# A change to a kernel

A Trainium2 kernel in raw Bass. Each change is traced through the code before it is run; then its result is given, and at the end why.

## The inputs

From the reference program:

~~~python
D_MODEL = 1024
BATCH = 1
SEQ = 128
DEPTH = 2
DEC_BATCH = 1
DEC_SEQ = 512
PAST_LEN = 128
GRID_W = 64
D_MIX = D_MODEL
D_ATTN = D_MIX // 2
D_CONV = D_MIX - D_ATTN
N_HEADS = 4
HEAD_DIM = D_ATTN // (2 * N_HEADS)
V_DIM = 2 * HEAD_DIM
CONV_W = 3
D_FF = 2816
ROPE_BASE = 10000.0
EPS = 1e-6
Q_BLOCK = 128
N_MOD = 6
D_IN = 3 * D_ATTN + 3 * D_CONV
SPLITS = (D_ATTN, 2 * D_ATTN, 3 * D_ATTN, 3 * D_ATTN + D_CONV, 3 * D_ATTN + 2 * D_CONV)
kernel_name = 'hybrid_diffattn_shortconv_dit_step'
_drawn_inputs = setup_inputs
def setup_inputs(seed: int = 0) -> dict:
    key = jax.random.key(seed)
    ks = jax.random.split(key, 24)
    f32 = jnp.float32
    nrm = lambda k, shape, s: jax.random.normal(k, shape, f32) * s
    return {
        'x_prompt': nrm(ks[0], (BATCH, SEQ, D_MODEL), 1.0),
        'x_sample': nrm(ks[1], (DEC_BATCH, DEC_SEQ, D_MODEL), 1.0),
        'cache_k': nrm(ks[2], (DEC_BATCH, DEPTH, PAST_LEN, N_HEADS, 2, HEAD_DIM), 1.0),
        'cache_v': nrm(ks[3], (DEC_BATCH, DEPTH, PAST_LEN, N_HEADS, V_DIM), 1.0),
        'c': nrm(ks[4], (DEC_BATCH, D_MODEL), 1.0),
        'c_ctx': nrm(ks[5], (D_MODEL,), 1.0),
        'w_mod': nrm(ks[6], (DEPTH, D_MODEL, N_MOD * D_MODEL), D_MODEL ** -0.5),
        'b_mod': nrm(ks[7], (DEPTH, N_MOD * D_MODEL), 0.02),
        'norm1_g': 1.0 + nrm(ks[8], (DEPTH, D_MODEL), 0.02),
        'w_in': nrm(ks[9], (DEPTH, D_MODEL, D_IN), D_MODEL ** -0.5),
        'q_norm_g': 1.0 + nrm(ks[10], (DEPTH, HEAD_DIM), 0.02),
        'k_norm_g': 1.0 + nrm(ks[11], (DEPTH, HEAD_DIM), 0.02),
        'lambda_q1': nrm(ks[12], (DEPTH, HEAD_DIM), 0.1),
        'lambda_k1': nrm(ks[13], (DEPTH, HEAD_DIM), 0.1),
        'lambda_q2': nrm(ks[14], (DEPTH, HEAD_DIM), 0.1),
        'lambda_k2': nrm(ks[15], (DEPTH, HEAD_DIM), 0.1),
        'subln_g': 1.0 + nrm(ks[16], (DEPTH, V_DIM), 0.02),
        'conv_w': nrm(ks[17], (DEPTH, CONV_W, D_CONV), CONV_W ** -0.5),
        'conv_norm_g': 1.0 + nrm(ks[18], (DEPTH, D_CONV), 0.02),
        'w_out': nrm(ks[19], (DEPTH, D_MIX, D_MODEL), D_MIX ** -0.5),
        'norm2_g': 1.0 + nrm(ks[20], (DEPTH, D_MODEL), 0.02),
        'w_up': nrm(ks[21], (DEPTH, D_MODEL, 2 * D_FF), D_MODEL ** -0.5),
        'ffn_conv_w': nrm(ks[22], (DEPTH, CONV_W, 2 * D_FF), CONV_W ** -0.5),
        'w_down': nrm(ks[23], (DEPTH, D_FF, D_MODEL), D_FF ** -0.5),
    }
def setup_inputs(seed=0):
    import zlib
    import numpy as np
    out = dict(_drawn_inputs(seed))
    spreads = {}
    factors = {'norm1_g': 2.932,
     'q_norm_g': 8.0,
     'lambda_q1': 3.171,
     'lambda_q2': 4.166,
     'lambda_k2': 5.615,
     'subln_g': 6.35,
     'conv_norm_g': 5.401,
     'norm2_g': 3.163}
    for name, (base, spread) in spreads.items():
        noise = np.random.default_rng([zlib.crc32(name.encode()), seed]).standard_normal(out[name].shape)
        drawn = base * np.exp(spread * noise) if base else spread * noise
        out[name] = __import__('jax').numpy.asarray(drawn.astype(out[name].dtype))
    for name, factor in factors.items():
        out[name] = (out[name] * factor).astype(out[name].dtype)
    return out
~~~

## The kernel

This version passes the check below. Parts that the changes do not touch are left out, as marked.

~~~python
import math
from contextlib import ExitStack
import concourse.bass as bass
import numpy as np
from concourse import mybir
F32 = mybir.dt.float32
F32R = mybir.dt.float32r
ALU = mybir.AluOpType
ACT = mybir.ActivationFunctionType
AX = mybir.AxisListType
ds = bass.ds
P = 128
D = 1024
KT = D // P
DEPTH = 2
SEQ, DEC, PAST = 128, 512, 128
NH, HD, VD = 4, 64, 128
D_ATTN = D_CONV = 512
FF = 2816
NMOD = 6
# ... lines 21 to 23 left out
T = 644
HALF = T // 2
C_PROMPT, C_SAMPLE = 1, 130
TOK_TILES = [C_PROMPT] + [C_SAMPLE + P * i for i in range(DEC // P)]
NT = len(TOK_TILES)
PIECES = [(C_PROMPT, SEQ, 0, C_PROMPT, 0), (C_SAMPLE, HALF - C_SAMPLE, 0, C_SAMPLE, 1),
# ... lines 30 to 32 left out
B_RMS = [(5, 6), (5, 6), (3, 4)]
B_SUM, C_SUM = 6, 400
N_KEY = PAST + DEC
TILE_SEQ = [0] + [1] * (DEC // P)
K_PROMPT, K_PAST, K_SAMPLE = 0, SEQ, SEQ + PAST
UC = 256
SLOT = KT * UC
QC, KH = 512, KT // 2
# ... lines 41 to 46 left out
CHUNKS = [6, 6, 5, 5]
CH0 = [0, 6, 12, 17]
S_LAYER = N_GATE - N_CLASSIC
FIRST = 1
HELD = CLASSIC[1]
BLK = KH * P
DW = 2 * P
MOD_PRE = 8
MOD_LAYER = 24
MOD_RING = MOD_LAYER - 8
RAW_SLOT = (N_SPLIT + MOD_RING) // 2
RAW_PRE = 0
MOD_PRE_G, MOD_LAYER_G = MOD_PRE // 2, MOD_LAYER // 2
NORM1, MIXN = 2 * KT, 2 * 4
NORMED = NORM1 + MIXN
# ... lines 62 to 67 stand in the diff
    split = [("split", n) for n in range(N_SPLIT)]
    order = split[0:4]
# ... lines 70 to 93 left out
def down_banks(c, m):
    last = bank_set(s_gates(c)[-1])
# ... lines 96 to 124 left out
OT_BANKS = [2, 3, 4, 0, 1]
MOD_BANK = 7
# ... lines 127 to 132 stand in the diff
                norm2_g, w_up, ffn_conv_w, w_down, ident_in, rope_in, y_prompt, y_sample, new_k, new_v):
    ctx = ExitStack()
    with ctx:
        def sb(name, shape, dt=F32, scope=None):
            return (scope or ctx).enter_context(nc.sbuf_tensor(name, shape, dt))
        def sem(name):
            return ctx.enter_context(nc.semaphore(name))
        x = sb("x", [P, KT, T])
        raw_all = sb("raw_all", [P, 9 * BLK])
# ... lines 142 to 144 left out
        w_hi = sb("w_hi", [P, 2, SLOT], F32R)
        w_lo = sb("w_lo", [P, 2, SLOT], F32R)
# ... lines 147 to 154 left out
        junk = sb("junk", [P, VD])
        rope = sb("rope", [P, 2, 4, HD])
        vecs = sb("vecs", [P, DEPTH, V_N])
        modv = sb("modv", [P, NMOD, KT, 2])
        gain = sb("gain", [P, KT, 2])
        cT = sb("cT", [P, KT, QUAD])
        mod_row = sb("mod_row", [P, 2 * UC])
        qkg = sb("qkg", [P, 2, DEPTH, HD])
        neglam = sb("neglam", [P, DEPTH])
        lam_s = sb("lam_s", [P, 4])
        eps = sb("eps", [P, 1])
# ... lines 166 to 179 left out
        h_hi = sb("h_hi", [P, KT, T], F32R, scope=mix)
        h_lo = sb("h_lo", [P, KT, T], F32R, scope=mix)
# ... lines 182 to 185 left out
        rope_q = sb("rope_q", [P, 2, 2, 4, HD], scope=mix)
# ... lines 187 to 193 left out
        hn = sb("hn", [P, 4, T], scope=norm)
# ... lines 195 to 229 left out
        hfull = sb("hfull", [P, KT, T], scope=plain)
# ... lines 231 to 233 left out
        ps = ctx.enter_context(nc.psum_tensor("ps", [P, 8, 512], F32))
# ... lines 235 to 238 left out
        raw = raw_all[:, 0:2 * SLOT].rearrange("p (b n) -> p b n", b=2)
# ... lines 240 to 246 left out
        raw_full = [sem("raw_full0"), sem("raw_full1")]
        pre_full = [sem("pre_full%d" % u) for u in range(MOD_PRE)]
        hi_done = [sem("hi_done0"), sem("hi_done1")]
        split_full = [sem("split_full0"), sem("split_full1")]
        unit_done = [sem("unit_done0"), sem("unit_done1")]
        mod_used = sem("mod_used")
        row_read, modT_full, mod_ready = sem("row_read"), sem("modT_full"), sem("mod_ready")
        c_in, small_in, rows_in, rope_full, xp_in, kv_in, out_done = (
            sem(s) for s in ("c_in", "small_in", "rows_in", "rope_full", "xp_in", "kv_in", "out_done"))
        part_in = [sem("part_in0"), sem("part_in1")]
        part_hi, part_lo = sem("part_hi"), sem("part_lo")
# ... lines 258 to 268 left out
        diag_ready, rb_full = sem("diag_ready"), sem("rb_full")
        tmp_ready, hh_ready, h_ready = sem("tmp_ready"), sem("hh_ready"), sem("h_ready")
# ... lines 271 to 280 left out
        out_full = sem("out_full")
        xr_ready, hh2_ready, h2_ready, tsum_ready, thi_ready, t_ready = (
# ... lines 283 to 289 stand in the diff
        up_lo = [sem("up_lo%d" % i) for i in range(4)]
# ... lines 291 to 315 left out
        def _(sp):
# ... lines 317 to 352 left out
            for l in range(DEPTH):
                def free_of_split(n):
                    sp.wait_ge(split_full[n % 2], usable(l, n))
                def free_of_mod(k):
                    sp.wait_ge(mod_used, l * MOD_LAYER + (MOD_PRE + k))
# ... lines 358 to 384 left out
                def gap_second():
                    sp.wait_ge(mix_ready, MIXN * (l + 1))
                    for i in range(2):
                        layer, unit = mod_source(2 * GAP_A[l] + 2 + i)
                        sp.dma_start(mod_x[:, i, :].rearrange("p (t n) -> p t n", n=UC),
                                     w_mod_v[:, layer * KT:(layer + 1) * KT, unit * UC:(unit + 1) * UC]
                                     ).then_inc(modx_full, 16)
                if l:
                    sp.wait_ge(dn_lo[1], dq(l - 1, len(CHUNKS) - 1, 3) + 1)
                    split_unit(1)
                for r in range(2, len(ORDER[l])):
                    before, j = ORDER[l][r - 2]
                    if l or r not in (3, 4):
                        free_of_split(j) if before == "split" else free_of_mod(j + 1)
                    kind, n = ORDER[l][r]
                    if l == 0 and r == 3:
                        sp.wait_ge(mod_used, 6)
                        first_mods(0, (0, 1))
                    elif l == 0 and r == 4:
                        sp.wait_ge(mod_used, 8)
# ... lines 405 to 466 left out
                def down_block(c, q):
                    last = s_gates(c)[-1]
                    if q == 0:
                        sp.wait_ge(up_lo[1], su(l, last) + 1)
                        for b in (2, 4, 5):
                            sp.wait_ge(sum_full[b], summed(l, last))
                    elif q == 1:
                        sp.wait_ge(up_lo[3], su(l, last) + 1)
                    else:
                        sp.wait_ge(dn_lo[q % 2], dq(l, c, q - 2) + 1)
                    k0 = l * (FF // P) + CH0[c]
                    sp.dma_start(raw[:, q % 2, 0:CHUNKS[c] * DW].rearrange("p (t n) -> p t n", n=DW),
                                 w_down_v[:, k0:k0 + CHUNKS[c], q * DW:(q + 1) * DW]).then_inc(dn_full[q % 2], 16)
# ... lines 480 to 497 left out
        def _(pool):
# ... lines 499 to 506 left out
                pool.dma_start(vrow[0:3 * V_FT - P, l, 2, :], fr[P:3 * V_FT, :]).then_inc(rows_in, 16)
# ... lines 508 to 513 stand in the diff
                if l:
                    pool.wait_ge(stat_full, 3 * l + 1)
# ... lines 516 to 519 left out
                pool.wait_ge(mod_used, MOD_LAYER * l + MOD_PRE + 4)
# ... lines 521 to 525 left out
                def add_block(dst, src, which):
                    pool.dma_start(raw_f[:, BLK * dst:BLK * (dst + 1)], raw_f[:, BLK * src:BLK * (src + 1)],
                                   accum_op=ALU.add).then_inc(sum_full[which], 16)
# ... lines 529 to 532 left out
                    add_block(b, a22, 1)
                pool.wait_ge(hi_done[1], l * SPLIT_SLOT + (G_U + 1) // 2 + 1)
# ... lines 535 to 540 stand in the diff
                    pool.wait_ge(blk_full[2], loaded(l, g, 2))
                    add_block(2, s1_block(g), 2)
# ... lines 543 to 561 left out
        def _(pe):
            mm = nc.tensor.matmul
            def gemm(out, b, kt, width, col, mov_hi, mov_lo):
                wh = w_hi[:, b, 0:kt * width].rearrange("p (t n) -> p t n", n=width)
                wl = w_lo[:, b, 0:kt * width].rearrange("p (t n) -> p t n", n=width)
                for k in range(kt):
                    mm(out, wh[:, k, col:col + P], mov_hi(k), start=k == 0, stop=False)
                    mm(out, wh[:, k, col:col + P], mov_lo(k), start=False, stop=False)
                    ins = mm(out, wl[:, k, col:col + P], mov_hi(k), start=False, stop=k == kt - 1)
                return ins
            def mod_sum(l, h, u, b, landed_at):
                if b == "x" or b == "t":
                    pe.wait_ge(modx_full if b == "x" else modt_full, 32 * (l + 1))
                    wu = (mod_x if b == "x" else mod_t)[:, u, :].rearrange("p (t n) -> p t n", n=UC)
                    if b == "t" and u == 0:
                        pe.wait_ge(mod_ready, MOD_LAYER_G * l + h + MOD_PRE_G)
# ... lines 578 to 584 stand in the diff
                        pe.wait_ge(mod_ready, h)
                    pe.wait_ge(pre_full[h + 4 * u], 32)
                    wu = pre_unit(h + 4 * u).rearrange("p (t n) -> p t n", n=UC)
                else:
                    pe.wait_ge(raw_full[b], landed_at)
                    wu = raw[:, b, :].rearrange("p (t n) -> p t n", n=UC)
                    if u == 0:
                        pe.wait_ge(mod_ready, MOD_LAYER_G * l + h + MOD_PRE_G)
# ... lines 593 to 599 stand in the diff
                if l is None:
# ... lines 601 to 613 stand in the diff
                        c0 = C_SUM + NT * last + t
                        ins = mm(ps[:, B_SUM, c0:c0 + 1], part[:, TOK_TILES[t]:TOK_TILES[t] + P], ones[:, 0:1],
                                 start=True, stop=True)
                ins.then_inc(stat_full, 1)
            def spread(l, which, t0=0, t1=NT):
                for t, off, n, h, p0 in TILE_CUTS:
                    if not t0 <= t < t1:
                        continue
                    if off == 0:
                        pe.wait_ge(diag_ready, 3 * NT * l + (NT * which + t + 1))
                    ins = mm(ps[:, B_RMS[which][h], p0:p0 + n], ones[:, :], diag[:, t * P + off:t * P + off + n],
                             start=True, stop=True)
                    if off + n == P:
                        ins.then_inc(rb_full, 1)
# ... lines 628 to 670 left out
            mm(ps[:, 1, 0:256], ones[0:1, :], brow[0:1, 512:768], start=True, stop=True)
            mm(ps[:, 0, :], ones[0:1, :], brow[0:1, 0:512], start=True, stop=True).then_inc(setup_full, 1)
            pe.wait_ge(cT_ready, 1)
            for u in range(2):
                mod_sum(None, 0, u, None, None)
            pe.wait_ge(rows_copied, 1)
            spread(0, 0, 0, 3)
            mod_turn(None, 0)
# ... lines 679 to 686 stand in the diff
                    wl = w_lo[:, b, :].rearrange("p (t n) -> p t n", n=QC)
                    mm(ps[:, t, :], h_hi[:, k, col:col + P], wh[:, i, :], start=k == 0, stop=False)
                    mm(ps[:, t, :], h_hi[:, k, col:col + P], wl[:, i, :], start=False, stop=False)
                    return mm(ps[:, t, :], h_lo[:, k, col:col + P], wh[:, i, :], start=False, stop=k == KT - 1)
# ... lines 691 to 697 left out
                def normed(k, t):
                    pe.wait_ge(h_ready, NORM1 * l + 2 * k + (2 if t else 1))
# ... lines 700 to 706 left out
                def first_pair_sum(h):
                    for u in range(2):
                        mod_sum(l, h, u, "q", None)
                if l == 0:
                    pe.wait_ge(part_lo, 1)
                    for k in range(KT - 2):
                        if k == 2:
                            pe.wait_ge(split_full[0], usable(l, 0))
                        elif k == KH:
                            pe.wait_ge(split_full[1], usable(l, 1))
# ... lines 717 to 725 left out
                    for t0, t1 in ((0, 3), (3, NT)):
                        for k in range(KT - 2, KT):
                            for t in range(t0, t1):
# ... lines 729 to 732 left out
                                if k == KT - 2 and t == 1:
                                    first_pair_sum(0)
                        if t0 == 0:
                            mod_turn(l, 0)
                    first_pair_sum(1)
                else:
                    pe.wait_ge(split_full[0], usable(l, 0))
# ... lines 740 to 752 stand in the diff
                            normed(k, t)
                            ins = qkv_step(1, t, k - KH)
                            if k == KT - 1:
# ... lines 756 to 762 stand in the diff
                ins.then_inc(qkT_full, 1)
                for p in range(1, 3):
                    pe.wait_ge(split_full[0], l * SPLIT_SLOT + 2 + p)
# ... lines 766 to 778 left out
                    pe.wait_ge(split_full[1], l * SPLIT_SLOT + 2 + p)
# ... lines 780 to 782 left out
                def conv_half(i):
                    n = C_U + i // 4
                    b, tile, h = n % 2, (i % 4) // 2, i % 2
                    if i % 4 == 0:
                        pe.wait_ge(split_full[b], usable(l, n))
# ... lines 788 to 797 left out
                def qk_scores(i):
# ... lines 799 to 803 left out
                    for s in range(2):
                        if t == 0:
                            parts, k0 = [(0, SEQ)], K_PROMPT
                        else:
                            parts, k0 = ([(512, N_KEY), (0, 512)], [(384, N_KEY), (0, 384)])[s], K_PAST
# ... lines 809 to 947 left out
                def product(b, part, bank, first):
                    out = ps[:, bank, 0:HALF]
                    hh, hl, slot = (hc_hi, hc_lo, part) if part < T1 else (ht_hi, ht_lo, part - T1)
                    for k in range(KH):
                        c0 = BLK * b + P * k
# ... lines 953 to 1048 left out
        def _(act):
            A = nc.scalar.activation
            def rows(l, h):
                if l is None:
                    act.wait_ge(mod_used, 2 * h + 2)
                    if h:
# ... lines 1055 to 1061 stand in the diff
            act.wait_ge(const_ready, 2)
            small = []
# ... lines 1064 to 1074 left out
            A(crow[:, :], crow[:, :], ACT.Silu).then_inc(silu_c, 1)
# ... lines 1076 to 1086 left out
            def rms_of(l, which, scale):
                act.wait_ge(sum_ready, 3 * l + (1 + which))
                A(rms5[:, :], rms5[:, :], ACT.Sqrt, bias=eps[:, :], scale=scale).then_inc(rms_ready, 1)
            rms_of(0, 0, 1.0 / D)
            def split_hi_of(l, n, i=None, size=SLOT):
# ... lines 1092 to 1096 left out
                A(w_hi[:, b, 0:size], raw[:, b, 0:size], ACT.Copy).then_inc(hi_done[b], 1)
            def part_split_hi(s):
                act.wait_ge(part_in[s], 16)
                A(w_hi[:, 0, s * 2 * QC:(s + 1) * 2 * QC], raw[:, 0, s * 2 * QC:(s + 1) * 2 * QC], ACT.Copy
                  ).then_inc(hi_done[0] if s else part_hi, 1)
# ... lines 1102 to 1105 left out
            A(lamb[:, :, :, :].rearrange("p a l n -> p (a l n)"), ps[:, 0, :], ACT.Copy).then_inc(rows_copied, 1)
            rows(None, 0)
            part_split_hi(0)
            for l in range(DEPTH):
                def split_hi(n, i=None, size=SLOT):
                    split_hi_of(l, n, i, size)
                def rms(which, scale):
                    rms_of(l, which, scale)
                def norm_hi(k):
                    for s, (c0, n) in enumerate(((C_PROMPT, SEQ), (C_SAMPLE, DEC))):
                        act.wait_ge(tmp_ready, NORMED * l + 2 * k + s + 1)
                        A(h_hi[:, k, c0:c0 + n], hn[:, k % 4, c0:c0 + n], ACT.Identity,
# ... lines 1118 to 1123 stand in the diff
                        part_split_hi(1)
                        rows(None, 1)
                        act.wait_ge(lam_ready, 1)
                        A(lam_s[:, :], lam_s[:, :], ACT.Exp).then_inc(lam_exp, 1)
                        A(junk[:, 0:1], eps[:, :], ACT.Sqrt)
                    elif l == 0 and k == 3:
                        split_hi(1)
                        rows(None, 2)
                    elif l == 0 and k == 5:
# ... lines 1133 to 1140 stand in the diff
                def qk_copy(n):
                    bank = 5 if n == 0 else 6 - (n - 1) % NT % 2
                    if n == 0:
                        dst = kT[:, :, K_PAST:K_PAST + P]
                    elif n <= NT:
                        dst = qT[:, :, (n - 1) * P:n * P]
                    else:
                        t = n - 1 - NT
                        c0 = K_PROMPT if t == 0 else K_SAMPLE + (t - 1) * P
                        dst = kT[:, :, c0:c0 + P]
                    act.wait_ge(qkT_full, 11 * l + (n + 1))
                    A(dst, ps[:, bank, :].rearrange("p (s n) -> p s n", n=P), ACT.Copy).then_inc(qkT_read, 1)
                def item(p, t):
# ... lines 1154 to 1161 left out
                    A(qraw[:, n % 2, :], ps[:, t, :], ACT.Copy).then_inc(qkv_read, 1)
# ... lines 1163 to 1167 left out
                for p in range(3):
                    for t in range(NT):
                        if t == NT - 1 and p:
                            rows(l, 2 * p)
                        if p:
                            qk_copy(1 + (p - 1) * NT + t)
                    if p:
                        split_hi(2 * p + 2)
# ... lines 1176 to 1182 stand in the diff
                        if t == NT - 1:
                            split_hi(2 * p + 3)
# ... lines 1185 to 1191 left out
                        A(v[:, t + (t > 0), :], ps[:, t, :], ACT.Copy).then_inc(v_ready, 1)
                for i in range(HALVES):
                    unit, tile, h = i // 4, (i % 4) // 2, i % 2
                    if unit % 3 == 0:
# ... lines 1196 to 1201 left out
                        A(cgb[:, tile, h * HALF:(h + 1) * HALF], ps[:, h, 0:HALF], ACT.Copy).then_inc(cg_read, 1)
                    if 1 <= i < ROUNDS + 1:
                        w = P if (i - 1) % NT == 0 else N_KEY
                        act.wait_ge(aT_full, ROUNDS * l + i)
                        A(aT[:, 0:w], probsT[:, 0:w], ACT.Copy).then_inc(aT_ready, 1)
# ... lines 1207 to 1219 left out
                    if 2 <= i < ROUNDS + 2:
# ... lines 1221 to 1225 left out
                        if r == ROUNDS - 1:
                            act.drain()
                            A(ssq_o[:, :], ssq_o[:, :], ACT.Sqrt, bias=eps[:, :], scale=1.0 / VD
                              ).then_inc(orms_ready, 1)
                for t in range(NT):
                    c0 = TOK_TILES[t]
# ... lines 1232 to 1237 left out
                for h in range(2):
                    for k in range(4):
                        act.wait_ge(tmp_ready, NORMED * l + (NORM1 + 4 * h + k + 1))
# ... lines 1241 to 1243 left out
                        ins.then_inc(hh_ready, 1)
# ... lines 1245 to 1249 left out
                for n in range(4):
                    square(2 * n)
                    if l < LAST:
                        rows(l, 6 + n)
                    square(2 * n + 1)
                    if n < 3:
# ... lines 1256 to 1269 stand in the diff
                    h_full(k)
                    h_high(k)
                    if k == 4:
                        act.wait_ge(modT_full, MOD_LAYER_G * l + (MOD_PRE_G + GAP_A[l] + 1))
                        rows(l, GAP_A[l] + 1)
                def combo_hi(part, kh, h, order):
                    act.wait_ge(tsum_ready, 4 * l + order)
                    A(t_part(part, 0), hfv[:, KH * kh:KH * (kh + 1), h, :], ACT.Copy).then_inc(thi_ready, 1)
# ... lines 1278 to 1295 left out
                def centre(g, s):
# ... lines 1297 to 1305 left out
                    A(cen[:, s, :], u[:, s, :], ACT.Copy, scale=vecs[:, l, w:w + 1]).then_inc(cen_ready, 1)
                def silu(g):
                    act.wait_ge(taps_ready, 2 * (N_GATE * l + g) + 1)
                    A(cen[:, 0, :], cen[:, 0, :], ACT.Silu).then_inc(silu_ready, 1)
# ... lines 1310 to 1365 left out
                for c in range(len(CHUNKS)):
# ... lines 1367 to 1396 left out
                    last = CH0[c] + CHUNKS[c] - 1
# ... lines 1398 to 1429 left out
        def _(dve):
# ... lines 1431 to 1441 left out
            def mod_post(l, h):
                dve.wait_ge(modT_full, MOD_LAYER_G * l + (MOD_PRE_G + h + 1))
                vec = (h // 2 + 2) % NMOD
                c0 = vec * KT + 4 * (h % 2)
# ... lines 1446 to 1475 left out
            for k in range(KT):
# ... lines 1477 to 1484 left out
                elif k == KT - 2:
                    dve.wait_ge(halves_ready, 1)
                    V.tensor_tensor(rms5[:, :], rms5[:, :], rms5b[:, :], ALU.add).then_inc(sum_ready, 1)
            dve.wait_ge(setup_full, 2)
            V.tensor_copy(vecs[:, 0, :], ps[:, 5, 0:V_N])
            def reciprocals_of(l, which):
                if l or which:
                    dve.wait_ge(stat_full, 3 * l + (1 + which))
                    V.tensor_reduce(rms5[:, :], ps[:, B_SUM, C_SUM:C_SUM + 2 * NT].rearrange(
                        "p (a t) -> p t a", a=2), axis=AX.X, op=ALU.add).then_inc(sum_ready, 1)
                dve.wait_ge(rms_ready, 3 * l + (1 + which))
                V.reciprocal(rms5[:, :], rms5[:, :])
                dve.drain()
# ... lines 1498 to 1501 left out
            def split_lo_of(l, n, i=None, size=SLOT):
                b = n % 2
                dve.wait_ge(hi_done[b], at(l * SPLIT_SLOT + (n // 2 + 1), i))
                V.tensor_tensor(w_lo[:, b, 0:size], raw[:, b, 0:size], w_hi[:, b, 0:size].bitcast(F32),
                                ALU.subtract).then_inc(split_full[b], 1)
# ... lines 1507 to 1513 left out
            dve.drain()
# ... lines 1515 to 1517 left out
            for l in range(DEPTH):
                def split_lo(n, i=None, size=SLOT):
                    split_lo_of(l, n, i, size)
                def gains(vec, gain_col, k0=0, k1=KT):
                    V.scalar_tensor_tensor(out=gain[:, k0:k1, :], in0=modv[:, vec + 1, k0:k1, :], scalar=1.0,
                                           in1=vecs[:, l, gain_col + k0:gain_col + k1].unsqueeze(2).broadcast_to(
# ... lines 1524 to 1534 stand in the diff
                        if i < k1:
                            if i >= 4:
                                dve.wait_ge(h_ready, NORM1 * l + 2 * (i - 3))
                            for c0, n, h, p0, s in PIECES:
                                ins = V.scalar_tensor_tensor(
                                    out=hn[:, i % 4, c0:c0 + n], in0=x[:, i, c0:c0 + n], scalar=gain[:, i, s:s + 1],
# ... lines 1541 to 1548 stand in the diff
                                dve.wait_ge(hh_ready, NORMED * l + 2 * k + s + 1)
                                V.scalar_tensor_tensor(
                                    out=h_lo[:, k, c0:c0 + n], in0=hn[:, k % 4, c0:c0 + n],
# ... lines 1552 to 1557 stand in the diff
                            V.memset(buf[:, :, a:e].bitcast(F32), 0.0)
                    dve.drain()
                if l:
                    clear_pads()
                    gains(0, V_N1)
                    dve.drain()
                    reciprocals(0)
# ... lines 1565 to 1570 stand in the diff
                        if k:
                            first_post(k // 2)
# ... lines 1573 to 1581 stand in the diff
                    dve.wait_ge(lam_exp, 1)
                    V.tensor_tensor(neglam[:, :], lam_s[:, DEPTH:2 * DEPTH], lam_s[:, 0:DEPTH], ALU.subtract)
# ... lines 1584 to 1604 stand in the diff
                    dve.wait_ge(qsq_ready, 2 * NT * l + (n + 1))
                    V.tensor_reduce(st8[:, n % 2, :], groups(sq[:, 0:D_ATTN]), axis=AX.X, op=ALU.add
                                    ).then_inc(qsum_ready, 1)
                for p in range(3):
                    if p:
                        split_lo(2 * p + 2)
# ... lines 1611 to 1618 stand in the diff
                        if t == NT - 1 and p:
# ... lines 1620 to 1626 left out
                        dve.drain()
                        V.tensor_tensor(groups(q), groups(q),
                                        st8[:, n % 2, :].unsqueeze(2).broadcast_to([P, 8, HD]), ALU.mult)
                        dve.drain()
# ... lines 1631 to 1639 left out
                        for m in range(2):
                            def member(ap, m):
                                return ap.rearrange("p (a m n) -> p a m n", m=2, n=16)[:, :, m, :]
# ... lines 1643 to 1645 left out
                        dve.drain()
                        V.tensor_tensor(qn[:, t, :], rt[:, 0, :], rt[:, 1, :], ALU.add).then_inc(qk_ready, 1)
# ... lines 1648 to 1719 left out
                for t in range(NT):
                    c0 = TOK_TILES[t]
# ... lines 1722 to 1849 left out
                def c11(g):
                    n = su(l, g)
                    dve.wait_ge(prod_done, 7 * n + 4)
                    dve.wait_ge(s1_ready, n + 1)
                    V.tensor_tensor(ub[:, 0, 0:HALF], ps[:, BANKS[bank_set(g)][2], 0:HALF], s1[:, :], ALU.add
                                    ).then_inc(c11_ready, 1)
                def c22(g):
                    n = su(l, g)
                    dve.wait_ge(prod_done, 7 * n + 5)
                    dve.wait_ge(p5_ready, n + 1)
                    V.scalar_tensor_tensor(out=ub[:, 1, HALF:T], in0=ps[:, BANKS[bank_set(g)][0], 0:HALF],
                                           scalar=-1.0, in1=p5[:, :], op0=ALU.mult, op1=ALU.subtract
                                           ).then_inc(c22_ready, 1)
# ... lines 1863 to 1871 left out
                V.tensor_tensor(h11, h11, h12, ALU.subtract).then_inc(tsum_ready, 1)
                V.tensor_tensor(h12, h22, h12, ALU.subtract).then_inc(tsum_ready, 1)
                dve.drain()
# ... lines 1875 to 1886 left out
                for c in range(len(CHUNKS)):
                    for g in s_gates(c):
# ... lines 1889 to 1895 left out
                        elif prev is not None:
                            first_taps(prev)
                            last_taps(prev)
                        if g == FIRST:
                            combo_lo(T4, h21, 4)
# ... lines 1901 to 1912 stand in the diff
                            up_split_lo(nxt, 2)
# ... lines 1914 to 1916 left out
                    last = CH0[c] + CHUNKS[c] - 1
                    first_taps(last)
                    last_taps(last)
# ... lines 1920 to 1988 left out
~~~

## The check

Each version is built for the chip and then run in the instruction-level simulator with its race detector on. The run must end, and the outputs must be finite and agree with the reference within bounds. A version can fail by a data race, a semaphore race, a deadlock, NaN or inf, wrong values, a read of memory that it has not written, or a refusal by the build. The simulator fills memory that was never written with NaN and refuses most reads of bytes that still belong to an earlier tile.

## Change 1, to the kernel above

~~~diff
--- before.py
+++ after.py
@@ -62,6 +62,7 @@
 LAG = 3
 QUAD = 32
 LAST = DEPTH - 1
+POOL_FULL = 2
 GAP_A = [10] * LAST + [6]
 def load_order(l):
     mod = [("mod", j) for j in range(MOD_LAYER)]
@@ -127,6 +128,8 @@
 PRE_SLOT = {0: 0, 4: 2, 1: 1, 5: 3, 2: 4, 6: 5, 3: 6, 7: 7}
 def mod_bank(l, h):
     return 2 if l is not None and h == GAP_A[l] + 1 else MOD_BANK
+def sum_bank(l, h):
+    return 4 if l and h == 1 else mod_bank(l, h)
 LAM_INIT = [0.8 - 0.6 * math.exp(-0.3 * i) for i in range(DEPTH)]
 def hybrid_step(nc, x_prompt, x_sample, cache_k, cache_v, c_sample, c_ctx, w_mod, b_mod, norm1_g, w_in, q_norm_g,
                 k_norm_g, lambda_q1, lambda_k1, lambda_q2, lambda_k2, subln_g, conv_w, conv_norm_g, w_out,
@@ -283,7 +286,7 @@
             sem(s) for s in ("xr_ready", "hh2_ready", "h2_ready", "tsum_ready", "thi_ready", "t_ready"))
         modq_full, v_in = [sem("modq_full%d" % u) for u in range(4)], sem("v_in")
         modx_full, modt_full = sem("modx_full"), sem("modt_full")
-        hf_ready, tap0_ready = sem("hf_ready"), sem("tap0_ready")
+        hf_ready, hp_ready, tap0_ready = sem("hf_ready"), sem("hp_ready"), sem("tap0_ready")
         blk_full = [sem("blk_full%d" % b) for b in range(9)]
         sum_full = {b: sem("sum_full%d" % b) for b in (1, 2, 4, 5)}
         up_hi = [sem("up_hi%d" % i) for i in range(4)]
@@ -508,6 +511,9 @@
             for i, src in enumerate((lambda_q1, lambda_k1, lambda_q2, lambda_k2, q_norm_g, k_norm_g)):
                 pool.dma_start(brow[0:1, i * P:(i + 1) * P], src.rearrange("(a l) n -> a (l n)", a=1)
                                ).then_inc(rows_in, 16)
+            pool.wait_ge(part_hi, 1)
+            nc.gpsimd.tensor_tensor(w_lo[:, 0, 0:2 * QC], raw[:, 0, 0:2 * QC], w_hi[:, 0, 0:2 * QC].bitcast(F32),
+                                    ALU.subtract).then_inc(part_lo, 1)
             pool.wait_ge(hh_ready, 4)
             pool.dma_start(rope[:, :, :, :], rope_in).then_inc(rope_full, 16)
             for l in range(DEPTH):
@@ -535,6 +541,11 @@
                 pool.wait_ge(diag_ready, 3 * NT * (l + 1))
                 nc.gpsimd.tensor_tensor(w_lo[:, 1, :], raw[:, 1, :], w_hi[:, 1, :].bitcast(F32), ALU.subtract
                                         ).then_inc(split_full[1], 1)
+                for k in range(POOL_FULL, KT):
+                    pool.wait_ge(xr_ready, KT * l + k + 1)
+                    part = hfull[:, k, C_PROMPT:C_PROMPT + SEQ]
+                    nc.gpsimd.tensor_scalar(part, part, gain[:, k, 0:1], modv[:, 3, k, 0:1], ALU.mult, ALU.add
+                                            ).then_inc(hp_ready, 1)
                 first_sum(FIRST)
                 for g in S_GATES:
                     pool.wait_ge(sum_full[1], summed(l, g))
@@ -578,7 +589,7 @@
                 elif b == "q":
                     pe.wait_ge(modq_full[2 * h + u], 16 * (l + 1))
                     wu = mod_q[:, 2 * h + u, :].rearrange("p (t n) -> p t n", n=UC)
-                    if u == 0:
+                    if u == 0 and not (l and h):
                         pe.wait_ge(mod_ready, MOD_LAYER_G * l + h + MOD_PRE_G)
                 elif l is None:
                     if h and u == 0:
@@ -593,7 +604,7 @@
                 for part in range(2):
                     for q in range(4):
                         k = 4 * part + q
-                        ins = mm(ps[QUAD * q:QUAD * (q + 1), mod_bank(l, h), u * UC:(u + 1) * UC], cT[:, k, :],
+                        ins = mm(ps[QUAD * q:QUAD * (q + 1), sum_bank(l, h), u * UC:(u + 1) * UC], cT[:, k, :],
                                  wu[:, k, :], start=part == 0, stop=part == 1)
                 ins.then_inc(mod_used, 1)
             def mod_turn(l, h):
@@ -601,13 +612,17 @@
                     pe.wait_ge(row_read, h + 1)
                 else:
                     pe.wait_ge(row_read, MOD_LAYER_G * l + h + (MOD_PRE_G + 1))
+                if l and h == 1:
+                    pe.wait_ge(mod_ready, MOD_LAYER_G * l + MOD_PRE_G + 1)
                 for t in range(4):
                     ins = nc.tensor.transpose(ps[:, mod_bank(l, h), t * P:(t + 1) * P],
                                               mod_row[:, t * P:(t + 1) * P], ident[:, :])
                 ins.then_inc(modT_full, 1)
-            def stat(l, which):
+            def stat(l, which, between=None):
                 pe.wait_ge(ssq_ready, 3 * l + (1 + which))
                 for last, part in enumerate((ssq, sq)):
+                    if last and between:
+                        between()
                     if last and which != 1:
                         pe.wait_ge(sq_ready, 16 * l + KT * (1 + which // 2))
                     for t in range(NT):
@@ -679,8 +694,12 @@
             spread(0, 0, 3, NT)
             for l in range(DEPTH):
                 if l:
-                    stat(l, 0)
+                    stat(l, 0, lambda: mod_sum(l, 0, 0, "q", None))
+                    mod_sum(l, 0, 1, "q", None)
                     spread(l, 0)
+                    mod_turn(l, 0)
+                    for u in range(2):
+                        mod_sum(l, 1, u, "q", None)
                 def qkv_step(b, t, i):
                     col, k = TOK_TILES[t], b * KH + i
                     wh = w_hi[:, b, :].rearrange("p (t n) -> p t n", n=QC)
@@ -740,13 +759,11 @@
                     for k in range(KH):
                         for t in range(NT):
                             normed(k, t)
+                            if k == 0 and t == NT - 1:
+                                pe.wait_ge(row_read, MOD_LAYER_G * l + (MOD_PRE_G + 2))
                             ins = qkv_step(0, t, k)
                         if k == KH - 1:
                             ins.then_inc(unit_done[0], 1)
-                        if k == 1:
-                            first_pair_sum(0)
-                        elif k == 3:
-                            mod_turn(l, 0)
                     pe.wait_ge(split_full[1], usable(l, 1))
                     for k in range(KH, KT):
                         for t in range(3):
@@ -756,7 +773,6 @@
                                 ins.then_inc(qkv_full, 1)
                     qkv_unit(1, 3)
                     qkv_unit(1, 4)
-                    first_pair_sum(1)
                 pe.wait_ge(kv_in, 16 * l + 16)
                 for s in range(4):
                     ins = nc.tensor.transpose(ps[:, 5, s * P:(s + 1) * P], kc[:, s * P:(s + 1) * P], ident[:, :])
@@ -1055,7 +1071,9 @@
                         act.wait_ge(modT_full, h)
                 else:
                     act.wait_ge(mod_used, MOD_LAYER * l + (MOD_PRE + 2 * h + 2))
-                A(mod_row[:, :], ps[:, mod_bank(l, h), :], ACT.Copy).then_inc(row_read, 1)
+                    if l and h == 1:
+                        act.wait_ge(modT_full, MOD_LAYER_G * l + (MOD_PRE_G + 1))
+                A(mod_row[:, :], ps[:, sum_bank(l, h), :], ACT.Copy).then_inc(row_read, 1)
             act.wait_ge(const_ready, 1)
             act.dma_start(crow[0:KT, :], c_ctx.rearrange("(t n) -> t n", n=P)).then_inc(c_in, 16)
             act.dma_start(crow[KT:2 * KT, :], c_sample.rearrange("b (t n) -> (b t) n", n=P)).then_inc(c_in, 16)
@@ -1118,6 +1136,7 @@
                           bias=modv[:, 0, k, s:s + 1]).then_inc(hh_ready, 1)
                 if l:
                     rms(0, 1.0 / D)
+                    rows(l, 0)
                 for k in range(KT):
                     norm_hi(k)
                     if l == 0 and k == 1:
@@ -1133,8 +1152,8 @@
                         rows(None, 3)
                     elif l and k == 3:
                         split_hi(1)
-                    elif l and k == 5:
-                        rows(l, 0)
+                    elif l and k == 1:
+                        rows(l, 1)
                 if l == 0:
                     rows(l, 0)
                 split_hi(2)
@@ -1176,7 +1195,7 @@
                     for t in range(2 if p == 0 else 0, NT):
                         if t == NT - 1 and p:
                             rows(l, 2 * p + 1)
-                        if t == 3 and p == 0:
+                        if t == 2 and p == 0 and l == 0:
                             rows(l, 1)
                         if t == NT - 1 and p == 0:
                             qk_copy(0)
@@ -1256,14 +1275,17 @@
                         split_hi(O_U + n + 2)
                 split_hi(G_U + 1)
                 rms(2, 1.0 / D)
+                A(junk[:, 1:2], eps[:, :], ACT.Silu)
                 def h_full(k):
                     act.wait_ge(xr_ready, KT * l + k + 1)
-                    for c0, n, s in ((C_PROMPT, SEQ, 0), (C_SAMPLE, DEC, 1)):
+                    for c0, n, s in ((C_PROMPT, SEQ, 0), (C_SAMPLE, DEC, 1))[0 if k < POOL_FULL else 1:]:
                         ins = A(hfull[:, k, c0:c0 + n], hfull[:, k, c0:c0 + n], ACT.Identity,
                                 bias=modv[:, 3, k, s:s + 1], scale=gain[:, k, s:s + 1])
                     ins.then_inc(hf_ready, 1)
                 def h_high(k):
                     act.wait_ge(hf_ready, KT * l + k + 1)
+                    if k >= POOL_FULL:
+                        act.wait_ge(hp_ready, (KT - POOL_FULL) * l + (k - POOL_FULL + 1))
                     base = k // KH * T
                     A(hb_hi[:, k % KH, base:base + T], hfull[:, k, :], ACT.Copy).then_inc(hh2_ready, 1)
                 for k in range(KT):
@@ -1524,11 +1546,36 @@
                                                [P, k1 - k0, 2]), op0=ALU.add, op1=ALU.mult)
                 def reciprocals(which):
                     reciprocals_of(l, which)
-                def part_split_lo(s):
-                    dve.wait_ge(hi_done[0] if s else part_hi, 1)
-                    part = slice(s * 2 * QC, (s + 1) * 2 * QC)
+                def second_part_lo():
+                    dve.wait_ge(hi_done[0], 1)
+                    part = slice(2 * QC, 4 * QC)
                     V.tensor_tensor(w_lo[:, 0, part], raw[:, 0, part], w_hi[:, 0, part].bitcast(F32), ALU.subtract
-                                    ).then_inc(split_full[0] if s else part_lo, 1)
+                                    ).then_inc(split_full[0], 1)
+                def norm_pair(k0):
+                    def scaled(i, pieces):
+                        for c0, n, h, p0, s in pieces:
+                            ins = V.scalar_tensor_tensor(
+                                out=hn[:, i % 4, c0:c0 + n], in0=x[:, i, c0:c0 + n], scalar=gain[:, i, s:s + 1],
+                                in1=ps[:, B_RMS[0][h], p0:p0 + n], op0=ALU.mult, op1=ALU.mult)
+                        ins.then_inc(tmp_ready, 1)
+                    def low(k, s):
+                        c0, n = ((C_PROMPT, SEQ), (C_SAMPLE, DEC))[s]
+                        dve.wait_ge(hh_ready, 2 * k + s + 1)
+                        V.scalar_tensor_tensor(
+                            out=h_lo[:, k, c0:c0 + n], in0=hn[:, k % 4, c0:c0 + n], scalar=modv[:, 0, k, s:s + 1],
+                            in1=h_hi[:, k, c0:c0 + n].bitcast(F32), op0=ALU.add, op1=ALU.subtract
+                            ).then_inc(h_ready, 1)
+                    if k0 == 0:
+                        dve.wait_ge(rb_full, NT)
+                    scaled(k0, PIECES[0:1])
+                    scaled(k0, PIECES[1:])
+                    low(k0, 0)
+                    scaled(k0 + 1, PIECES[0:1])
+                    low(k0, 1)
+                    scaled(k0 + 1, PIECES[1:])
+                    low(k0 + 1, 0)
+                    low(k0 + 1, 1)
+                    dve.drain()
                 def norm_tiles(k0, k1):
                     dve.wait_ge(rb_full, 3 * NT * l + NT)
                     for i in range(k0, k1 + 1):
@@ -1541,8 +1588,6 @@
                                     in1=ps[:, B_RMS[0][h], p0:p0 + n], op0=ALU.mult, op1=ALU.mult)
                                 if c0 != C_SAMPLE:
                                     ins.then_inc(tmp_ready, 1)
-                        if i == 0 and l == 0:
-                            part_split_lo(0)
                         if i >= k0 + 1:
                             k = i - 1
                             for s, (c0, n) in enumerate(((C_PROMPT, SEQ), (C_SAMPLE, DEC))):
@@ -1552,6 +1597,19 @@
                                     scalar=modv[:, 0, k, s:s + 1], in1=h_hi[:, k, c0:c0 + n].bitcast(F32),
                                     op0=ALU.add, op1=ALU.subtract).then_inc(h_ready, 1)
                     dve.drain()
+                def rope_tables():
+                    dve.wait_ge(mod_used, MOD_LAYER * l + MOD_PRE + 1)
+                    dve.wait_ge(rope_full, 16)
+                    for a in range(2):
+                        g4 = qkg[:, a, l, :].unsqueeze(1).broadcast_to([P, 4, HD])
+                        V.tensor_tensor(rope_q[:, a, 0, :, :], rope[:, 0, :, :], g4, ALU.mult)
+                        for m in range(2):
+                            def member(ap, m):
+                                return ap.rearrange("p (a m n) -> p a m n", m=2, n=16)[:, :, m, :]
+                            V.tensor_tensor(member(rope_q[:, a, 1, :, :].rearrange("p t n -> p (t n)"), m),
+                                            member(rope[:, 1, :, :].rearrange("p t n -> p (t n)"), m),
+                                            g4.rearrange("p t (a m n) -> p t a m n", m=2, n=16)[:, :, :, 1 - m, :],
+                                            ALU.mult)
                 def clear_pads():
                     for buf in (h_hi, h_lo):
                         for a, e in ((0, 1), (C_SAMPLE - 1, C_SAMPLE), (T - 2, T)):
@@ -1565,6 +1623,7 @@
                     norm_tiles(0, 4)
                     split_lo(1)
                     norm_tiles(4, KT)
+                    rope_tables()
                     mod_post(l, 0)
                 else:
                     for k in range(0, KT, 2):
@@ -1573,9 +1632,9 @@
                         dve.drain()
                         gains(0, V_N1, k, k + 2)
                         dve.drain()
-                        norm_tiles(k, k + 2)
+                        norm_pair(k)
                         if k == 0:
-                            part_split_lo(1)
+                            second_part_lo()
                             clear_pads()
                         elif k == 2:
                             split_lo(1)
@@ -1584,21 +1643,9 @@
                     dve.drain()
                     for j in range(DEPTH):
                         V.tensor_scalar(neglam[:, j:j + 1], neglam[:, j:j + 1], -LAM_INIT[j], None, ALU.add)
+                    rope_tables()
                     mod_post(l, 0)
                 split_lo(2)
-                def rope_tables():
-                    dve.wait_ge(mod_used, MOD_LAYER * l + MOD_PRE + 1)
-                    dve.wait_ge(rope_full, 16)
-                    for a in range(2):
-                        g4 = qkg[:, a, l, :].unsqueeze(1).broadcast_to([P, 4, HD])
-                        V.tensor_tensor(rope_q[:, a, 0, :, :], rope[:, 0, :, :], g4, ALU.mult)
-                        for m in range(2):
-                            def member(ap, m):
-                                return ap.rearrange("p (a m n) -> p a m n", m=2, n=16)[:, :, m, :]
-                            V.tensor_tensor(member(rope_q[:, a, 1, :, :].rearrange("p t n -> p (t n)"), m),
-                                            member(rope[:, 1, :, :].rearrange("p t n -> p (t n)"), m),
-                                            g4.rearrange("p t (a m n) -> p t a m n", m=2, n=16)[:, :, :, 1 - m, :],
-                                            ALU.mult)
                 def groups(ap):
                     return ap.rearrange("p (g n) -> p g n", n=HD)
                 def group_sums(n):
@@ -1611,8 +1658,6 @@
                         mod_post(l, 2 * p)
                     for t in range(NT if p < 2 else 0):
                         n = NT * p + t
-                        if t == 1 and p == 0:
-                            rope_tables()
                         if t == 3 and p == 0:
                             mod_post(l, 1)
                             split_lo(3)
@@ -1901,12 +1946,17 @@
                         up_split_lo(g, 3)
                         if prev is not None and prev != HELD:
                             gate_mult(prev)
+                        if g == FIRST:
+                            c11(g)
+                            c22(g)
                         if nxt is not None:
                             up_split_lo(nxt, 0)
-                        c11(g)
+                        if g != FIRST:
+                            c11(g)
                         if prev is not None:
                             gate_lo(prev)
-                        c22(g)
+                        if g != FIRST:
+                            c22(g)
                         if nxt is not None:
                             up_split_lo(nxt, 1)
                             c12(g)
~~~

### Trace

1. The hunks in order:
- `POOL_FULL = 2`.
- `sum_bank`: bank 4 for layer 1, h 1.
- New semaphore `hp_ready`.
- Pool takes the first part of low split 0 (`raw`, `w_hi`, `w_lo`, `part_hi`, `part_lo`).
- Pool scales the prompt columns of `hfull` for k 2..7.
- `mod_sum` skips a `mod_ready` wait for layer 1, h 1, and writes `sum_bank`; `mod_turn` gains that wait; `stat` gains `between`.
- PE layer 1: both "q" sums and one turn move ahead of QKV, with a `row_read` wait before bank 4 is reused.
- ACT: `rows(1,0)` and `rows(1,1)` earlier, `rows(0,1)` at t 2, a Silu on `junk`, and a shorter `h_full`.
- DVE: `norm_pair` and `second_part_lo` for layer 0, earlier `rope_tables`, and `c11`/`c22` moved for `FIRST`.

2. `norm_pair(0)`: `tmp_ready` reaches 1 and 2 for k 0. `low(0,0)` waits `hh_ready` 1, `low(0,1)` waits 2, then k 1 uses 3 and 4. The last trip, k0=6, waits 13 to 16. Each `norm_hi` needs `tmp_ready` 2k+s+1, which is already issued before the matching `low`: no cycle. The old `h_ready` wait guarded reuse of `hn[:, i % 4]`. At i=4 that slot was read by `low(0,*)` and by ACT. The `hh_ready` waits cover ACT, and the `dve.drain()` closing each pair covers DVE. This closes.

3. Layer 1 mod counts: by layer 1, `mod_ready` is 4+12=16, matching `12*1+0+4` for h 0. `rows(1,0)` waits `mod_used` 24+8+2=34, met by the u=0 sum in `between` and the u=1 sum after `stat`. But `rms(0)` on ACT precedes `rows(1,0)` and needs only `sum_ready`, which DVE gives after `stat_full`, so there is no cycle. `mod_turn(1,0)` waits `row_read` 17. The h 1 sums then bring `mod_used` to 36, and `rows(1,1)` waits 36 and `modT_full` 17.

4. Can bank 4 be overwritten before ACT reads it? PE waits `row_read` 12+4+2=18 at k 0, t 4, before `qkv_step(0, 4, 0)`. ACT gives it after `norm_hi(1)`, which needs only DVE's `norm_tiles`. PE's earlier waits, t 0..3 of k 0, need `h_ready` 17 and 18, also from that loop. No cycle. `mod_turn(1,1)` waits `mod_ready` 17, set by `mod_post(1,0)` after the norm loop, so bank 7 is read before it is rewritten. `mod_row` is protected by ACT's added `modT_full` wait. Bank 4's earlier use by down products is decided in `down_banks`, most of which is left out.

5. Pool's `hfull` columns: Pool waits `xr_ready` 8l+k+1, writes 1..128, and increments `hp_ready`. For k=2 `h_high` waits 6l+1, for k=7 6l+6: exact. ACT now writes columns 130..641 there, disjoint. `h_high` reads both after `hf_ready` and `hp_ready`, and `hh2_ready` carries the order onward. `gain` and `modv` reach Pool through `xr_ready` from DVE. Operands are SBUF only, so Pool may take them. The Pool wait precedes `first_sum`; `xr_ready` k does not depend on printed work behind it. The line issuing `xr_ready` is left out.

6. `rope_tables` at layer 0 waits `mod_used` 9. PE gives it in `first_pair_sum(0)` at k=6, t=1, which needs h k 6, issued before. `rope_full` 16 comes from Pool after `hh_ready` 4 and `part_lo`'s instruction: reachable. In layer 1, `mod_used` 33 still follows all layer 0 matmuls, since matmuls complete in program order, and the norm loop's `hh_ready` waits cover ACT's readers of any aliased bytes.

7. `c11(FIRST)` and `c22(FIRST)` now run before `up_split_lo(nxt, 0)`. They wait for products 4 and 5 of the same gate, whose low splits 0..3 are behind them. Whether PE or ACT needs the next gate's low split first lies in left-out lines. The Silu writes `junk[:, 1:2]`; the printed writer of `junk` is ACT too.

8. Pool's new split: `pool.wait_ge(part_hi, 1)`, then it reads `raw[:, 0, 0:2 * QC]` (elements 0..1023) and `w_hi`, writes `w_lo` 0..1023, and increments `part_lo`. Is the writer of those bytes ordered first? ACT waits `part_in[0]` 16 and then increments `part_hi`: yes. PE waits `part_lo` 1 before using k 0 and 1: yes. Later writes of `w_hi`/`w_lo` slot 0 come behind PE's use of the unit, though the wait itself sits in left-out lines of `split_hi_of`.

9. Who overwrites `raw` slot 0 next, and is Pool's read before it? `order = split[0:4]`, so `ORDER[0][0]` is ("split", 0). SP at r=2, layer 0, takes `if l or r not in (3, 4)`, true for r=2, and runs `free_of_split(0)`, that is `sp.wait_ge(split_full[0], usable(0, 0))`. That is the count PE waits for at k 2, first reached by the second part's increment. The new transfer, split 2, goes to slot 0, since split n uses `b = n % 2`, and it covers elements 0..2047.

10. Which work does that increment prove finished? Before the change, DVE did both parts on one queue, the first incrementing `part_lo` and the second `split_full[0]`, so a DVE `dve.drain()` in `norm_tiles` lay between them. Now `second_part_lo` waits only `hi_done[0]` 1 and increments `split_full[0]`. `hi_done[0]` comes from `part_split_hi(1)` on ACT, behind `part_in[1]` and `norm_hi(0..1)`. Neither ACT nor DVE waits `part_lo` there.

11. Might an indirect chain carry it? `norm_pair(0)` waits `rb_full` 5, from PE's `spread(0, 0, 3, NT)`, which stands before `pe.wait_ge(part_lo, 1)`. `modT_full` for `mod_turn(None, 0)` also precedes that wait. `hh_ready` 4 comes from ACT alone. Pool's next signal, `rope_full`, is first awaited by DVE much later. SP's `mod_used` 6 is waited at r=3, after the r=2 transfer, so it cannot protect it. No printed line links Pool's read to SP's write. SP's opening lines 317 to 352 and 358 to 384 are left out; they could help by awaiting `part_lo` or PE work behind it.

12. So elements 0..1023 of `raw` slot 0 are read by Pool and written by the DMA with only `part_hi` as common ancestor. Pool would usually be done by then, but no semaphore says so, and its own DMA issues ahead of the subtraction may delay it.

13. Weighing: the counts of the mod, norm and `hp_ready` changes agree, and no cycle appears in printed lines. The one open edge is the Pool read of `raw` against the load of split 2, early in layer 0. A detector that follows orderings should report it first. The forecast is a data race, with reserve for a left-out SP wait.

Verdict before the run: it fails with a data race (chance of passing: 27 in 100).

### Result

The version failed with a data race.

~~~text
RaceCondition: Single-core race (core 0)
WRITE(raw_all) without proper synchronization with prior op READ(raw_all) which is Pool instruction #16, but this WRITE is only synchronized with Pool instructions through #4. The current op is SDMA packets on HWDGE queue of SP (qSPDynamicHW) engines 0,1,2,3,4,5,6,7,8,9,10,11,12,13,14,15 (#24 on engine 0).
Prior Instruction I-949 :  PL TensorTensor wait:S[part_hi]>=1 out=[dt.float32r@w_lo_set:[[4096, 128], [1, 1024]]] in=[dt.float32@raw_all_set:[[4608, 128], [1, 1024]], dt.float32@w_hi_set:[[4096, 128], [1, 1024]]] op=AluOpType.subtract  update:S[part_lo]++1
Current Instruction I-77 :  SP DMACopy wait:S[split_full0]>=2 out=[dt.float32@raw_all_set:[[4608, 128], [512, 2], [1, 512]]] in=[dt.float32@in_w_in_dram_set+512:[[3072, 128], [393216, 2], [1, 512]]] queue=qSPDynamicHW mode=Copy oob_is_err=True cce_op=AluOpType.bypass single_packet=False ant_dge_precooked=True  update:S[raw_full0]+=16
~~~

## Trying a fix

Steps 8 to 12 found it: the Pool read #16 of `raw_all` elements 0..1023 signals only `part_lo`, while the SP load of split 2 waits `split_full0` >= 2. `second_part_lo` should await `part_lo`, so its increment again covers both halves for every waiter.

~~~diff
--- before.py
+++ after.py
@@ -1548,4 +1548,5 @@
                     reciprocals_of(l, which)
                 def second_part_lo():
+                    dve.wait_ge(part_lo, 1)
                     dve.wait_ge(hi_done[0], 1)
                     part = slice(2 * QC, 4 * QC)
~~~

The load's count of `split_full[0]` now includes an increment issued after DVE has seen Pool's subtraction finish, so the read precedes the write. Pool needs `part_hi`, which ACT gives before its layer loop, so a cycle is unlikely, although some Pool lines are left out. The larger risk is a second fault behind the first: reuse of banks 4 and 7 in layer 1, the early `rope_tables`, or the reordered `c11` and `c22`. Chance of passing: 71 in 100.

The patched version passed the check.

The run confirms that the reported race is gone and that no second fault shows in the simulator; the patched version was not run on a chip. The patch cures the fault and keeps Pool's subtraction. It gives up an overlap: the second part on DVE, and all DVE work behind it, now follows Pool's part. SP could instead wait for `part_lo` beside `free_of_split(j)` at r = 2 of layer 0.

## Why change 1 failed

A semaphore raised by one engine vouches for another engine's read only where a wait has carried that read into its chain. The rule comes from the code and the message. Before the change both parts ran on DVE's one queue, with the `dve.drain()` of `norm_tiles` between them, so the second part's increment also vouched for the first read.

A chip could be harmed too. The SBUF page of the Trainium skill says that a DVE operation with two SBUF inputs can block a Pool operation that reads SBUF, so Pool may lag, read new weights and form wrong low parts. This is not run on a chip.

The trace in hindsight. Steps 8 to 11 decided it: the Pool read of slot 0, the `split_full[0]` wait, and no chain from Pool to SP.

Step 9's "it covers elements 0..2047" holds for split 2 as a whole, since `split_hi(2)` reads all of `SLOT`, but not for the one DMA that the message names: that DMA writes 2 × 512 = 1024 elements per partition, the first two 512-wide tiles. They are the same 1024 elements that Pool reads.

The result settles the doubt of step 11: no left-out SP line orders the read. The value of `usable(0, 0)` was left out; the message shows 2, and `second_part_lo` gives only one of the two, so the other increment likely lies in left-out code. The bank 4 history in step 4, the `xr_ready` producer in step 5 and the `FIRST` ordering in step 7 rested on left-out lines. The patched version passed with those parts unchanged, so the simulator accepts them.

To carry over. When part of a buffer's readers moves to another engine, check that the waits before the buffer's next write, taken together, also cover the moved reader, since the old count may have covered it only through the former engine's order.
